# A change to a kernel

A Trainium2 kernel in raw Bass. Each change is traced through the code before it is run; then its result is given, and at the end why.

## The inputs

From the reference program:

~~~python
D_MODEL = 1024
BATCH = 1
SEQ = 512
DEPTH = 1
CTX_LEN = 256
GRID_W = 64
D_F = D_MODEL // 2
N_FG = 4
FG = D_F // N_FG
D_M = D_MODEL // 2
N_H = 4
DH = D_M // N_H
CHUNK = 64
CONV_K = 3
N_GATE_KINDS = 4
FORGET_BIAS_LO = 3.0
FORGET_BIAS_HI = 6.0
N_BRANCH = 2
N_EXPERTS = 16
CAP_FACTOR = 2
D_FF_E = D_MODEL
EPS = 1e-6
OFF_F = 0
OFF_QK = OFF_F + D_F
OFF_V = OFF_QK + 2 * D_M
OFF_O = OFF_V + D_M
OFF_G = OFF_O + D_M
OFF_BR = OFF_G + N_GATE_KINDS * N_H
IN_COLS = OFF_BR + N_BRANCH * D_MODEL
MEM_LEN = 256
CONV_DIM = 512
CONV_WIDTH = 31
FOX_HEADS = 8
FOX_HEAD_DIM = 64
FOX_DIM = FOX_HEADS * FOX_HEAD_DIM
Q_BLOCK = 128
XA_HEADS = 4
XA_HEAD_DIM = 128
XA_DIM = XA_HEADS * XA_HEAD_DIM
N_GROUPS = 4
EXPERTS_PER_GROUP = 4
N_EXPERTS_2 = N_GROUPS * EXPERTS_PER_GROUP
TOP_K = 2
EXPERT_FF = 256
SPLITS = (2 * CONV_DIM, FOX_DIM, FOX_DIM, FOX_DIM, FOX_HEADS, D_MODEL, D_MODEL)
IN_COLS_2 = sum(SPLITS)
_drawn_inputs = setup_inputs
def setup_inputs(seed=0):
    out = dict(first_inputs(seed))
    for name, value in second_inputs(seed + 1).items():
        if name != "x":
            out[name + "_2"] = value
    return out
def setup_inputs(seed=0):
    import zlib
    import numpy as np
    out = dict(_drawn_inputs(seed))
    spreads = {}
    factors = {'ctx': 2.721,
     'c_ctx': 2.727,
     'g_norm1': 3.52,
     'g_norm2': 3.233,
     'conv_dw_b_2': 3.342,
     'conv_ln_b_2': 4.357,
     'router_group_b_2': 4.934,
     'router_expert_b_2': 3.768}
    for name, (base, spread) in spreads.items():
        noise = np.random.default_rng([zlib.crc32(name.encode()), seed]).standard_normal(out[name].shape)
        drawn = base * np.exp(spread * noise) if base else spread * noise
        out[name] = __import__('jax').numpy.asarray(drawn.astype(out[name].dtype))
    for name, factor in factors.items():
        out[name] = (out[name] * factor).astype(out[name].dtype)
    return out
~~~

## The kernel

This version passes the check below. Parts that the changes do not touch are left out, as marked.

~~~python
from contextlib import ExitStack
import numpy as np
import concourse.bass as bass
from concourse import mybir
from concourse.alu_op_type import AluOpType as ALU
ACT = mybir.ActivationFunctionType
F32 = mybir.dt.float32
F32R = mybir.dt.float32r
AX_X = mybir.AxisListType.X
P = 128
T = 512
TC = 256
D = 1024
KD = D // P
TT = T // P
# ... lines 16 to 22 left out
QK_SCALE = float(P) ** -0.5
# ... lines 24 to 33 left out
W2_GLU, W2_Q, W2_K, W2_V, W2_C, W2_A = 512, 1024, 1536, 2048, 2568, 3592
E2 = NG * EPG
BLK = 32
GROUP_STEP = 4
# ... lines 38 to 43 stand in the diff
VEC["conv2d"] = 128
VEC["dw_b"], VEC["ln_g"], VEC["ln_b"] = 200, 204, 208
VEC["dw_w"] = 212
NVEC = 336
NORMS = {name: i for i, name in enumerate(["nc", "n1", "nm", "n2", "nf", "n3", "n4"])}
# ... lines 49 to 51 left out
WIDE = {name: i + 1 for i, name in enumerate(["n1", "n2", "nf", "n3", "n4"])}
# ... lines 53 to 55 left out
SEVEN_OF = {name: i for i, name in enumerate(["brB0", "brB1", "wo0", "ga0", "ga1", "w2o0"])}
QUARTER_EV = {"brB0": 0, "brB1": 11, "ga0": 22, "ga1": 33}
QUARTER_ADD = {"brB0": 0, "brB1": 3, "wo0": 6, "ga0": 20, "ga1": 23, "w2o0": 26}
SUMS_OF = {"gates": 0, "merged": 1, "gates2": 2, "merged2": 3}
def seven_done(name, which, half=1):
    return 14 * SEVEN_OF[name] + 2 * SEVEN.index(which) + half + 1
def norm_out(name, k):
    return (KD + 1) * NORMS[name] + k + 2
PRODUCT_STAGES = [
    ("cT_mm", 4), ("xT_mm", 8), ("vec_mm", 1), ("k_mm", 8), ("v_mm", 6), ("u_mm", 4), ("gate_mm", 1), ("rows_mm", 1),
    ("q_mm", 4), ("tokg_mm", 1), ("kc_mm", 2), ("o_mm", 4), ("C0_mm", 4), ("Z_mm", 4), ("fu_mm", 4), ("yf_mm", 8), ("mT_mm", 4),
# ... lines 67 to 73 stand in the diff
    ("yf_ev", 8), ("ym_ev", 8), ("htok_ev", 8), ("km_ev", 4), ("vm_ev", 2), ("hu_ready", 8), ("glu_ev", 4), ("v2_ev", 4),
    ("q2_ev", 4), ("k2_ev", 4), ("ln_sq", 4), ("c_ready", 4), ("xa_in", 8),
# ... lines 76 to 82 stand in the diff
CONST = {"ident": 0, "ones": 128, "s_le_j": 256, "s_ge_j": 384, "future": 512, "dft": 640, "iota": 896, "pick": 960, "fold": 962, "desc": 982, "column": 986, "first": 990, "thresh": 994, "both_norms": 1010, "final_norm": 1011, "eps2": 1012, "column_row": 1013}
NCONST = 1017
def constant_tables():
    i, j = np.arange(P)[:, None], np.arange(P)[None, :]
# ... lines 87 to 100 left out
    table[:, 986:990] = NQUAD * other
    table[:, 990:994] = EPG * other
    table[:, 994:1010] = BLK * np.arange(T // BLK)[None, :]
# ... lines 104 to 107 left out
    table[:, 1013:1017] = BLK * NQUAD * other
    n, m = np.arange(T // 2)[:, None], np.arange(T)[None, :]
    angle = 2 * np.pi * (n * m % T) / T
    norm = float(T * P) ** -0.5
# ... lines 112 to 114 left out
def build(nc, A, out):
    with ExitStack() as ctx:
# ... lines 117 to 119 left out
        def sem(name):
            name = next((shared for shared, stages in SHARED.items() if name in stages), name)
            if name not in sems:
                sems[name] = ctx.enter_context(nc.semaphore(name))
            return sems[name]
        def reached(name, value):
            return sem(name), value + next((stages[name] for stages in SHARED.values() if name in stages), 0)
# ... lines 127 to 132 left out
        ring = sb("weight_slots", P, NSLOT, 4096)
        xT = sb("xT", P, KD, T)
        H = sb("H", P, KD, T + TC)
        R14 = area("R14", 8192)
        R1, R2, R3, R4 = (R14[:, 2048 * i:2048 * (i + 1)] for i in range(4))
        R5 = sb("R5", P, 2064)
        R6 = area("R6", 4096)
        R7 = area("R7", 4104)
        SM = area("SM", 3072)
# ... lines 142 to 158 left out
        y_rows = nc.dram_tensor("y_rows", (P * NQUAD, D), F32, kind="Internal").ap()
        def full(a):
            return a.bitcast(F32)
        ident = const[:, 0:128]
# ... lines 163 to 171 left out
        PS = [ctx.enter_context(nc.psum_tensor(f"bank{i}", [P, 512], F32)) for i in range(8)]
# ... lines 173 to 276 left out
        for name, dims in (("log", (TT, 20)), ("gmax", (TT,)), ("gpre", (TT, 4)), ("gexp", (TT, 4)), ("key", (TT, 4)), ("top", (TT,)),
                           ("gsel", (TT, 4)), ("mix", (TT, 4, 4)), ("esel", (TT, 4)), ("emax", (TT,)), ("d", (TT, 4)), ("p", (TT, 4)),
                           ("m1", (TT, 4)), ("d2", (TT, 4)), ("m2", (TT, 4)), ("chosen", (TT, 4, 4)), ("zero", (E2,)), ("gsum", (TT,)), ("pg", (TT,)),
                           ("psum", (TT,)), ("comb", (TT, 4, 4)), ("pos", (TT, 4, 4)), ("hit", (TT, 4, 4))):
            n = int(np.prod(dims))
            a = R7[:, c:c + n]
            if name == "chosen":
                chosen_rows = R7[:, c:c + n + E2]
# ... lines 285 to 291 left out
        over = R7[:, 1024:1280].rearrange("p (e n) -> p e n", e=E2)
        begun = R7[0:1, 1280:1280 + 4 * NQUAD * E2].rearrange("p (b e) -> p b e", b=4 * NQUAD)
        nblk, ends, before, first_block = (R7[:, 2048 + E2 * i:2048 + E2 * (i + 1)] for i in range(4))
        shifts, shift = (R7[:, 2128 + NG * i:2128 + NG * (i + 1)] for i in range(2))
        room = R7[:, 2136:2137]
        expert_row = R7[0:1, 2144:2144 + 4 * NQUAD]
        expert_prev = R7[0:1, 2192:2192 + 4 * NQUAD]
        pos8 = R7[:, 2240:2248]
        pos2 = pos8.rearrange("p (a t) -> p a t", a=2)
        wt2 = tokg[:, 0:2 * TT].rearrange("p (a t) -> p a t", a=2)
        c_row = rowsB[:, :]
        cb = C0[:, :, :, :].rearrange("p a b c -> p (a b c)")[:, 0:1024].rearrange("p (e n) -> p e n", e=2)
        Pbuf = [SM[:, 0:2560], R6[:, 0:2560]]
        PT2 = R6[:, 2560:3840]
# ... lines 306 to 308 left out
        sigA = R6[:, :].rearrange("p (k t) -> p k t", k=KD)
        xa_sq = SM[:, 512:1536].rearrange("p (a n) -> p a n", a=2)
        S_BANKS = ((6, 7), (4, 5), (6, 7), (4, 5))
        tmp2 = SM[:, 0:1024].rearrange("p (a n) -> p a n", a=2)
        Px = R6[:, :].rearrange("p (h i m) -> p h i m", h=4, i=TT)
        PTx = R7[:, 0:4096].rearrange("p (h m q) -> p h m q", h=4, m=2)
# ... lines 315 to 317 left out
        h2_stage = R6[:, :].rearrange("p (t d) -> p t d", t=TT)
        column, first, thresh = (const[:, CONST[n]:CONST[n] + k] for n, k in (("column", NG), ("first", NSLOT), ("thresh", T // BLK)))
        column_row = const[:, CONST["column_row"]:CONST["column_row"] + NSLOT]
        pos_in = R7[:, 2256:2256 + 2 * TT * NSLOT].rearrange("p (a t c) -> p a t c", a=2, c=NSLOT)
        first_rows = R7[:, 3072:3072 + T].rearrange("p (t s) -> p t s", t=TT)
        second_rows = R7[:, 3584:3584 + T].rearrange("p (t s) -> p t s", t=TT)
        desc = const[:, CONST["desc"]:CONST["desc"] + 4].unsqueeze(1).broadcast_to([P, TT, 4])
        xb = [SM[:, 1024 * a:1024 * (a + 1)].rearrange("p (k s) -> p k s", k=KD) for a in range(2)]
        h_flat = H[:, :, :].rearrange("p k t -> p (k t)")
        x_flat = xT[:, :, :].rearrange("p k t -> p (k t)")
        x_tok2 = h_flat[:, 0:4096].rearrange("p (t d) -> p t d", t=TT)
        rows_in = [a[:, D * i:D * (i + 1)] for a, n in ((R5, 2), (h_flat[:, 4096:6144], 2), (x_flat, 4), (R6, 4)) for i in range(n)]
        sgb = R7[:, 0:FF]
        hb = R7[:, FF:2 * FF]
        hbT = R7[:, 2 * FF:3 * FF].rearrange("p (i s) -> p i s", i=2)
        ybuf = [R7[:, 1024 * (a + 1):1024 * (a + 2)] for a in range(2)]
        g_out = C0[:, :, :, :].rearrange("p a b c -> p (a b c)")[:, 0:D]
        ring_jk = [ring[:, i, :].rearrange("p (j k n) -> p j k n", j=2, k=KD) for i in range(NSLOT)]
        down_s = R14[:, :].rearrange("p (s n) -> p s n", s=NSLOT)
        moe_gain = small[:, 56:64]
        row_zeros = C0[:, :, :, :].rearrange("p a b c -> p (a b c)")[:, 0:D]
# ... lines 339 to 347 stand in the diff
        rec = small[:, 16:24].rearrange("p (t e) -> p t e", t=TT)
        def quarters(a):
            m, n = a.shape[1] // 2, a.shape[2] // 2
            return {"11": a[:, 0:m, 0:n], "12": a[:, 0:m, n:2 * n], "21": a[:, m:2 * m, 0:n], "22": a[:, m:2 * m, n:2 * n]}
# ... lines 352 to 356 left out
        s1, s2 = four(SM[:, 0:1024]), four(SM[:, 1024:2048])
        s1_second, s2_second = four(SM[:, 1024:2048]), four(SM[:, 2048:3072])
# ... lines 359 to 363 left out
        gate2_sums = [four(R4[:, 0:1024]), four(R4[:, 1024:2048]), gate_in2["12"], four(SM[:, 0:1024])]
# ... lines 365 to 421 left out
        moe_slots = [(R14[:, 2048:6144], sem("early_slot_arrived"), 0)]
# ... lines 423 to 436 left out
        def _(sp):
# ... lines 438 to 465 left out
            for n, (name, src, free, value) in enumerate(W):
# ... lines 467 to 471 left out
                sp.dma_start(ring[:, n % NSLOT, 0:width].rearrange("p (k n) -> p k n", k=src.shape[1]), src).then_inc(arrived[n % NSLOT], 16)
            def expert_slot(pair, i):
# ... lines 474 to 477 left out
                rows = "(q e) (p k) n -> p q e k n" if i < 8 else "(q e) (k p) n -> p q e k n"
# ... lines 479 to 502 left out
            for n, (name, src, free, value) in enumerate(W2):
# ... lines 504 to 508 left out
                sp.dma_start(ring[:, s, :].rearrange("p (k n) -> p k n", k=src.shape[1]), src).then_inc(arrived[s], 16)
            def load_half(i, half, expert, changed=None):
                name = ("expert_w_gate_2", "expert_w_up_2")[half]
                src = A[name][0].rearrange("e (p k) n -> p e k n", p=P)[:, expert, :, :]
                dst = ring_jk[i][:, half:half + 1, :, :]
                if changed is None:
                    sp.dma_start(dst, src).then_inc(sem(f"half{half}_in"), 16)
                else:
                    sp.dma_start(dst, src, cond=changed).then_inc(sem(f"half{half}_in"), 16)
# ... lines 518 to 537 left out
            sp.dma_start(g_out, A["norm_final_g_2"].rearrange("(a n) -> a n", a=1).broadcast_to([P, D])).then_inc(sem("g_out_in"), 16)
            sp.wait_ge(*reached("block_tables", 1))
# ... lines 540 to 558 left out
            for t in range(TT):
                sp.wait_ge(sem("out_ready"), t + 1)
                sp.dma_start(out[0, 128 * t:128 * (t + 1), :], out_tok[:, t, :]).then_inc(sem("out_written"), 16)
# ... lines 562 to 568 left out
        def rms_root(act, name, bank, dst):
            act.wait_ge(sem("rms_sum"), KD * NORMS[name] + KD)
            act.activation(dst, bank, ACT.Sqrt, bias=small[:, 40:41], scale=1.0 / D).then_inc(sem("rms_std"), 1)
# ... lines 572 to 584 left out
        def wide_sum(pe, name, part_bank, bank):
# ... lines 586 to 591 left out
            nc.tensor.matmul(bank[:, :], pick[:, 0:1].broadcast_to([P, P]), sum_parts, start=True, stop=True).then_inc(sem("rms_fold"), 1)
        def rms_scale(dve, name, src, dst, width, std_, rstd_, gain):
# ... lines 594 to 596 left out
            for k in range(KD):
                nc.vector.scalar_tensor_tensor(out=dst(k), in0=src(k), scalar=gain(k), in1=rstd_,
                                               op0=ALU.mult, op1=ALU.mult).then_inc(sem("rms_out"), 1)
        @block.scalar
        def _(act):
# ... lines 602 to 612 left out
            for i, name in enumerate(("c", "c_ctx")):
# ... lines 614 to 622 left out
            def thin_copy(stage, dst, bank):
                act.wait_ge(sem("thin_mm"), stage)
                act.activation(dst, bank, ACT.Copy).then_inc(sem("thin_ev"), 1)
            for j in range(8):
                act.wait_ge(sem("conv_k"), 3 * (j + 1) if j < 4 else 12 + 9 * (j - 3))
                dst, src = (kcT[:, j, :], acc[:, j % 2, 0:TC]) if j < 4 else (kT[:, j - 4, :], acc[:, j % 2, :])
                act.activation(dst, src, ACT.Silu).then_inc(sem("k_silu"), 1)
            for t in range(TA):
                act.wait_ge(*reached("v_mm", t + 1))
                dst = Vx[:, t, :, 0:128] if t < TT else Vc[:, t - TT, :, 0:128]
                act.activation(dst, PS[(4, 5, 6, 7)[t % 4]][:, :].rearrange("p (h d) -> p h d", h=NH), ACT.Copy).then_inc(sem("v_ev"), 1)
# ... lines 634 to 653 left out
            for j in range(4):
                act.wait_ge(*reached("o_mm", j + 1))
                act.activation(oT[:, j, :], PS[j][:, :], ACT.Sigmoid).then_inc(sem("o_ev"), 1)
# ... lines 657 to 663 stand in the diff
                act.activation(Z[:, t, :, :], PS[4 + t][:, :].rearrange("p (g n) -> p g n", g=NH), ACT.Copy).then_inc(sem("Z_ev"), 1)
            for g in range(4):
                act.wait_ge(*reached("fu_mm", g + 1))
# ... lines 667 to 706 left out
            def quarter_gates(name):
                dst, added = quarters(gate_out[name]), QUARTER_ADD[name]
                def partial(which, quarter):
                    for half in range(2):
                        act.wait_ge(sem("seven_mm"), seven_done(name, which, half))
                        act.activation(dst[quarter][:, half, :], bank_half(name, 0, half), ACT.Copy).then_inc(sem("quarter_ev"), 1)
                def gate(quarter, adds):
                    act.wait_ge(sem("quarter_add"), added + adds)
                    act.activation(dst[quarter], dst[quarter], ACT.Sigmoid).then_inc(sem("quarter_ev"), 1)
# ... lines 716 to 720 left out
                for half in range(2):
                    act.wait_ge(sem("seven_mm"), seven_done(name, "P4", half))
                    act.activation(dst["21"][:, half, :], bank_half(name, 0, half), ACT.Sigmoid).then_inc(sem("quarter_ev"), 1)
# ... lines 724 to 802 left out
            for name, dst, b0 in (("q2", q2, 4), ("k2", k2, 0)):
                if name == "k2":
                    log_sigmoid()
                for j in range(4):
                    act.wait_ge(*reached(*(key_done(j) if name == "k2" else ("q2_mm", j + 1))))
                    act.activation(dst[:, j, :], PS[b0 + j][:, :], ACT.Copy).then_inc(sem(f"{name}_ev"), 1)
# ... lines 809 to 903 left out
            def x_squares(j):
                half, t = j // TT, j % TT
                act.wait_ge(*reached("xtok_v", j + 1))
                if half:
                    act.wait_ge(*reached("x_sq", t + 1))
                act.activation(x_sq[:, t, :], x_tok2[:, t, 512 * half:512 * half + 512], ACT.Square, accum_out=x_ss[:, j:j + 1]).then_inc(sem("x_sq"), 1)
# ... lines 910 to 915 left out
            act.wait_ge(*reached("x_ss", 1))
            act.activation(x_std4, x_ss4, ACT.Sqrt, bias=small[:, 40:41], scale=1.0 / D).then_inc(sem("x_root"), 1)
            act.activation(small[:, 42:43], small[:, 40:41], ACT.Exp)
            def h_row(t):
                act.activation(h2_stage[:, t, :].rearrange("p (k q) -> p k q", k=KD), x_tok2[:, t, :].rearrange("p (q k) -> p k q", k=KD), ACT.Copy, scale=x_rstd4[:, t:t + 1]).then_inc(sem("h_rows"), 1)
            act.wait_ge(*reached("x_inverse", 1))
            act.wait_ge(*reached("xtok_v", 2 * TT))
# ... lines 923 to 937 left out
                if q:
                    act.wait_ge(sem("down_halves"), 2 * q)
                act.activation(hbT, PS[5][:, 0:FF].rearrange("p (i s) -> p i s", i=2), ACT.Copy).then_inc(sem("q_hidT"), 1)
# ... lines 941 to 949 stand in the diff
                    act.dma_start(by_step[q, c], ybuf[q % 2][BLK * c:BLK * (c + 1), :]).then_inc(sem(f"y_out{q % 2}"), 16)
            def load_rows(q):
                by_step = x_rows.rearrange("(c q r) d -> q c r d", c=NSLOT, q=NQUAD)
                for c in range(NSLOT):
                    act.dma_start(rows_in[q][BLK * c:BLK * (c + 1), :], by_step[q, c]).then_inc(sem(f"rows_in{q % 4}"), 16)
# ... lines 955 to 957 left out
            for q in range(NQUAD):
# ... lines 959 to 961 left out
                if q + 4 < NQUAD:
                    load_rows(q + 4)
                if q:
                    y_out(q - 1)
            hidden_turned(NQUAD - 1)
# ... lines 967 to 973 stand in the diff
        @block.vector
        def _(dve):
            nc.vector.memset(silu_c[:, :, :], 0.0).then_inc(sem("zeros_ready"), 1)
# ... lines 977 to 1023 left out
            def conv(name, j, bank, taps, width, height, tile, silu_free):
# ... lines 1025 to 1029 left out
                for i, (dy, dx) in enumerate(order):
# ... lines 1031 to 1083 left out
            for rows in (fwd, bwd):
                for c0, n in ((0, T), (T, TC)):
                    scan(rows, cum_r, lf_r, n, c0, 0.0, ALU.add, zero_r).then_inc(sem("rows_v"), 1)
# ... lines 1087 to 1097 left out
            for rows in (fwd, bwd):
                scan(rows, Mrow, a_r, T, 0, m0[rows], ALU.max, a_r).then_inc(sem("rows_v"), 1)
# ... lines 1100 to 1177 left out
            def input_sums(of, src, dst, which=(0, 1, 2, 3)):
                n = 4 * SUMS_OF[of]
                for i in which:
# ... lines 1181 to 1190 left out
                    nc.vector.tensor_tensor(dst[i], a, b, ALU.subtract).then_inc(sem("input_sum"), 1)
# ... lines 1192 to 1205 left out
            def quarter_sums(name, s2, between, blend=None, at_end=None):
                dst, ev = quarters(gate_out[name]), QUARTER_EV[name]
                def add(quarter, i, which, copies):
                    dve.wait_ge(sem("seven_mm"), seven_done(name, which))
                    dve.wait_ge(sem("quarter_ev"), ev + copies)
                    nc.vector.tensor_tensor(dst[quarter], dst[quarter], bank_pair(name, i), ALU.add).then_inc(sem("quarter_add"), 1)
# ... lines 1212 to 1234 left out
            def quarter_residual(name, s2, gain, done):
                x, n = quarters(xT[:, 0:4, :]), QUARTER_ADD[name]
                def add(quarter, i, which, after=0):
                    for half in range(2):
                        j = half + (2 if quarter[0] == "2" else 0)
                        dst = x[quarter][:, half, :]
# ... lines 1241 to 1281 left out
            nc.vector.memset(R7[:, 0:3584], 0.0).then_inc(sem("r_zero"), 1)
# ... lines 1283 to 1287 left out
            nc.vector.tensor_tensor(logit, lg, lmax.unsqueeze(2).broadcast_to([P, TT, NE]), ALU.subtract).then_inc(sem("aff_v"), 1)
# ... lines 1289 to 1293 left out
            nc.vector.tensor_tensor(aff[:, :, 0:NE], logit, linv.unsqueeze(2).broadcast_to([P, TT, NE]), ALU.mult).then_inc(sem("aff_v"), 1)
# ... lines 1295 to 1303 left out
            nc.vector.tensor_scalar(taken, work, -1.0, None, ALU.is_equal).then_inc(sem("top_v"), 1)
# ... lines 1305 to 1313 left out
            nc.vector.tensor_tensor(wsmall[:, :, 40:60], wsmall[:, :, 40:60], v("moe", 0, KD).unsqueeze(2).broadcast_to([P, KD, 20]), ALU.mult).then_inc(sem("router_w"), 1)
            def pick_slots(pair):
                nc.vector.tensor_tensor(selc, iota.unsqueeze(1).unsqueeze(1).broadcast_to([P, TT, 2, CAP]),
                                        slot_t[:, :, bass.ds(pair * 2, 2)].unsqueeze(3).broadcast_to([P, TT, 2, CAP]), ALU.is_equal).then_inc(sem("sel_v"), 1)
            def weigh_slots(pair):
                nc.vector.tensor_tensor(gc, selc, aff[:, :, bass.ds(pair * 2, 2)].unsqueeze(3).broadcast_to([P, TT, 2, CAP]), ALU.mult).then_inc(sem("gc_v"), 1)
# ... lines 1320 to 1517 left out
            def x_turned_whole(j):
                half, t = j // TT, j % TT
                dve.wait_ge(sem("xtok_mm"), j + 1)
                nc.vector.tensor_copy(x_tok2[:, t, 512 * half:512 * half + 512], PS[4 + t][:, :]).then_inc(sem("xtok_v"), 1)
# ... lines 1522 to 1529 left out
            nc.vector.tensor_tensor(x_ss4, x_ss[:, 0:TT], x_ss[:, TT:2 * TT], ALU.add).then_inc(sem("x_ss"), 1)
            dve.wait_ge(*reached("x_root", 1))
            nc.vector.reciprocal(x_rstd4, x_std4).then_inc(sem("x_inverse"), 1)
            dve.wait_ge(*reached("x_inverse", 1))
            chain = [0]
            def step(ins):
                chain[0] += 1
                ins.then_inc(sem("g_v"), 1)
                dve.wait_ge(sem("g_v"), chain[0])
            def tt(o, a, b, op):
                step(nc.vector.tensor_tensor(o, a, b, op))
# ... lines 1541 to 1571 left out
            tt(rt["chosen"], over_groups(rt["gsel"]), in_groups(rt["m1"]), ALU.mult)
            dve.sem_inc(sem("chosen"), 1)
            dve.wait_ge(*reached("rank_mm", 1))
            tt(over, thresh.unsqueeze(1).broadcast_to([P, E2, T // BLK]), PS[2][:, 64:64 + E2].unsqueeze(2).broadcast_to([P, E2, T // BLK]), ALU.is_lt)
            step(nc.vector.reduce_sum(nblk, over, AX_X))
            step(nc.vector.tensor_tensor_scan(ends, nblk, zero16, 0.0, ALU.add, ALU.add))
            tt(before, ends, nblk, ALU.subtract)
            tt(shifts, column, before[:, 0:E2:EPG], ALU.subtract)
            step(nc.vector.tensor_tensor_scan(shift, shifts, shifts, 0.0, ALU.max, ALU.max))
            step(nc.vector.tensor_scalar(room, ends[:, E2 - 1:E2], -1.0, float(4 * NQUAD), ALU.mult, ALU.add))
            step(nc.vector.tensor_scalar(shift, shift, room, None, ALU.min))
            tt(first_block.rearrange("p (g j) -> p g j", g=NG), before.rearrange("p (g j) -> p g j", g=NG), shift.unsqueeze(2).broadcast_to([P, NG, EPG]), ALU.add)
            pos = rt["pos"].rearrange("p t g j -> p t (g j)")
            step(nc.vector.scalar_tensor_tensor(out=pos, in0=first_block.unsqueeze(1).broadcast_to([P, TT, E2]), scalar=float(BLK),
                                                in1=PS[2][:, 0:64].rearrange("p (t e) -> p t e", t=TT), op0=ALU.mult, op1=ALU.add))
            tt(rt["pos"], rt["pos"], rt["chosen"], ALU.mult)
            step(nc.vector.reduce_max(pos2[:, 0, :], pos, AX_X))
            nc.vector.tensor_scalar(token_slot[:, 0:TT], pos2[:, 0, :], -1.0, 0.0, ALU.add, ALU.max).then_inc(sem("token_slots"), 1)
            step(nc.vector.reduce_sum(pos2[:, 1, :], pos, AX_X))
            tt(pos2[:, 1, :], pos2[:, 1, :], pos2[:, 0, :], ALU.subtract)
            nc.vector.tensor_scalar(token_slot[:, TT:2 * TT], pos2[:, 1, :], -1.0, 0.0, ALU.add, ALU.max).then_inc(sem("token_slots"), 1)
            step(nc.vector.tensor_tensor(pos_in, pos2.unsqueeze(3).broadcast_to([P, 2, TT, NSLOT]),
                                         column_row.unsqueeze(1).unsqueeze(1).broadcast_to([P, 2, TT, NSLOT]), ALU.subtract))
            in_block = iota[:, 0:BLK].unsqueeze(1).unsqueeze(1).broadcast_to([P, TT, NSLOT, BLK])
            for a, rows in enumerate((first_rows, second_rows)):
                nc.vector.tensor_tensor(rows.rearrange("p t (c r) -> p t c r", c=NSLOT), in_block, pos_in[:, a, :, :].unsqueeze(3).broadcast_to([P, TT, NSLOT, BLK]),
                                        ALU.is_equal).then_inc(sem("first_hits"), 1)
            dve.wait_ge(*reached("first_hits", 2))
            nc.vector.tensor_tensor(first_rows, first_rows, second_rows, ALU.add).then_inc(sem("first_hits"), 1)
            by_column = expert_prev.rearrange("a (c q) -> a c q", c=NSLOT)
            step(nc.vector.tensor_copy(by_column[:, :, 0], first[0:1, :]))
            tt(begun, iota[0:1, 0:4 * NQUAD].unsqueeze(2).broadcast_to([1, 4 * NQUAD, E2]), first_block[0:1, :].unsqueeze(1).broadcast_to([1, 4 * NQUAD, E2]), ALU.is_gt)
            step(nc.vector.reduce_sum(expert_row, begun, AX_X))
            step(nc.vector.tensor_scalar(expert_row, expert_row, -1.0, None, ALU.add))
            step(nc.vector.tensor_copy(by_column[:, :, 1:NQUAD], expert_row.rearrange("a (c q) -> a c q", c=NSLOT)[:, :, 0:NQUAD - 1]))
            step(nc.vector.tensor_copy(block_expert[:, :], expert_row))
            nc.vector.tensor_tensor(expert_change[:, :], expert_row, expert_prev, ALU.not_equal).then_inc(sem("block_tables"), 1)
            dve.wait_ge(sem("g_s"), 2)
            step(nc.vector.reduce_sum(rt["gsum"], rt["gexp"], AX_X))
            step(nc.vector.reciprocal(rt["pg"], rt["gsum"]))
            tt(rt["p"], rt["p"], rt["m1"], ALU.mult)
            step(nc.vector.reduce_sum(rt["psum"], rt["p"], AX_X))
            step(nc.vector.reciprocal(rt["psum"], rt["psum"]))
            tt(rt["psum"], rt["psum"], rt["pg"], ALU.mult)
            tt(rt["p"], rt["p"], last4(rt["psum"]), ALU.mult)
            tt(rt["comb"], over_groups(rt["gsel"]), in_groups(rt["p"]), ALU.mult)
            for a in range(2):
                hit = rt["hit"].rearrange("p t g j -> p t (g j)")
                tt(hit, pos, pos2[:, a, :].unsqueeze(2).broadcast_to([P, TT, E2]), ALU.is_equal)
                tt(rt["hit"], rt["hit"], rt["comb"], ALU.mult)
                step(nc.vector.reduce_sum(wt2[:, a, :], hit, AX_X))
            def x_turned(q):
                for i in range(2):
                    dve.wait_ge(sem("q_turn_x"), 2 * q + i + 1)
                    if q >= 2:
                        dve.wait_ge(sem("gate_up_halves"), 2 * (q - 1))
                    nc.vector.tensor_tensor(xb[q % 2][:, 4 * i:4 * i + 4, :], PS[i][:, :].rearrange("p (k s) -> p k s", k=4),
                                            moe_gain[:, 4 * i:4 * i + 4].unsqueeze(2).broadcast_to([P, 4, P]), ALU.mult).then_inc(sem("q_xb"), 1)
            def hidden(q):
                dve.wait_ge(sem("b_silu"), q + 1)
                if q:
# ... lines 1633 to 1644 stand in the diff
                    if a == 0:
                        dve.wait_ge(sem(f"y_in{t}"), 16 * 2)
                    else:
                        dve.wait_ge(*reached("out_sum", 2 * t + 1))
                    nc.vector.scalar_tensor_tensor(out=x_tok2[:, t, :], in0=y_in[a][:, t, :], scalar=wt2[:, a, t:t + 1], in1=x_tok2[:, t, :],
                                                   op0=ALU.mult, op1=ALU.add).then_inc(sem("out_sum"), 1)
            def scale_out(t):
                dve.wait_ge(sem("out_root"), t + 1)
                nc.vector.reciprocal(out_rstd[:, t:t + 1], out_std[:, t:t + 1]).then_inc(sem("out_inverse"), 1)
# ... lines 1654 to 1661 stand in the diff
        @block.gpsimd
        def _(pool):
            nc.gpsimd.memset(wsmall[:, :, 60:72], 0.0).then_inc(sem("zeros_by_pool"), 1)
            nc.gpsimd.memset(row_zeros, 0.0).then_inc(sem("zeros_by_pool"), 1)
            pool.wait_ge(sem("zeros_by_pool"), 2)
# ... lines 1667 to 1673 stand in the diff
                    pool.wait_ge(*reached("h_rows", t + 1))
# ... lines 1675 to 1681 stand in the diff
        @block.tensor
        def _(pe):
            freed = {}
# ... lines 1685 to 1689 left out
            def product(dst, pairs):
                for i, (lhsT, rhs) in enumerate(pairs):
                    ins = nc.tensor.matmul(dst, lhsT, rhs, start=(i == 0), stop=(i == len(pairs) - 1))
# ... lines 1693 to 1695 left out
            for j in range(4):
                b = take(4 + j, "cT_ev", j + 1)
                for i in range(4):
                    k, t = 2 * j + i // 2, i % 2
                    ins = nc.tensor.transpose(b[:, 128 * i:128 * (i + 1)], c_tok[:, t, 128 * k:128 * (k + 1)], ident)
# ... lines 1701 to 1703 left out
            for k in range(KD):
                b = take(k % 4, "xT_ev", k + 1)
                for t in range(TT):
                    ins = nc.tensor.transpose(b[:, 128 * t:128 * (t + 1)], x_tok[:, t, 128 * k:128 * (k + 1)], ident)
# ... lines 1708 to 1710 left out
            for i, (n, c) in enumerate(((128, 0), (84, 128), (124, 212))):
                ins = nc.tensor.transpose(b[:, c:c + n], vpack[0:n, i, :], ident[0:n, 0:n])
# ... lines 1713 to 1867 left out
            for h in range(NH):
                for e in range(2):
                    b = take(e, "mb_ev", 2 * h + e + 1)
                    r = 32 * e + h
                    nc.tensor.matmul(b[:, :], ident[0:36, r:r + 1].broadcast_to([36, 128]), Mrow[:, :], start=True, stop=True).then_inc(sem("mb_mm"), 1)
# ... lines 1873 to 2096 left out
            for k in range(KD):
# ... lines 2098 to 2104 left out
                if k == 6:
                    pe.wait_ge(sem("rms_part"), WIDE["n3"])
                    nc.tensor.matmul(take(4, "rms_std", NORMS["nf"] + 1)[:, :], both_norms.broadcast_to([P, P]), sum_parts, start=True, stop=True).then_inc(sem("rms_fold"), 1)
                    nc.tensor.matmul(take(6, "rms_std", NORMS["n3"] + 1)[:, :], final_norm.broadcast_to([P, P]), sum_parts, start=True, stop=True).then_inc(sem("rms_fold"), 1)
# ... lines 2109 to 2142 left out
            def decays(hp):
                for e in range(2):
                    b = take(6 + e, "cb_ev", 2 * hp + e + 1)
                    h = 2 * hp + e
                    nc.tensor.matmul(b[:, :], ident[0:FOX_H, h:h + 1].broadcast_to([FOX_H, 128]), c_row[0:FOX_H, :], start=True, stop=True).then_inc(sem("cb_mm"), 1)
# ... lines 2148 to 2251 left out
            nc.tensor.matmul(take(4, "rms_std", NORMS["n4"] + 1)[:, :], pick[:, 0:1].broadcast_to([P, P]), sum_parts, start=True, stop=True).then_inc(sem("rms_fold"), 1)
# ... lines 2253 to 2288 left out
            pe.wait_ge(*reached("chosen", 1))
            pe.wait_ge(sem("x4"), KD)
            b = take(2, "token_slots", 2)
            chosen = rt["chosen"].rearrange("p t g j -> p t (g j)")
            pe.wait_ge(sem("r_zero"), 4)
            nc.tensor.matmul(b[:, 0:E2 * (TT + 1)], const[:, CONST["s_le_j"]:CONST["s_le_j"] + P], chosen_rows, start=True, stop=False)
            for t in range(TT):
                n = TT - t
                ins = nc.tensor.matmul(b[:, E2 * (t + 1):E2 * (TT + 1)].rearrange("p (n e) -> p n e", n=n), ones, chosen[:, t:t + 1, :].broadcast_to([P, n, E2]),
                                       start=False, stop=(t == TT - 1))
            ins.then_inc(sem("rank_mm"), 1)
            def pick_rows():
                pe.wait_ge(*reached("h_rows", TT))
                pe.wait_ge(*reached("first_hits", 3))
                for i in range(2):
# ... lines 2304 to 2306 left out
                    ins.then_inc(sem("q_turn_x"), 1)
            def turn_rows(q):
                pe.wait_ge(sem(f"rows_in{q % 4}"), 16 * NSLOT * (q // 4 + (1 if q % 4 else 0)))
                for i in range(2):
                    if q:
                        pe.wait_ge(sem("q_xb"), 2 * (q - 1) + i + 1)
                    for k in range(4):
                        c = 128 * (4 * i + k)
                        ins = nc.tensor.transpose(PS[i][:, 128 * k:128 * (k + 1)], rows_in[q][:, c:c + 128], ident)
                    ins.then_inc(sem("q_turn_x"), 1)
            def turn_hidden(q):
# ... lines 2318 to 2320 left out
                for f in range(2):
                    ins = nc.tensor.transpose(PS[5][:, 128 * f:128 * (f + 1)], hb[:, 128 * f:128 * (f + 1)], ident)
                ins.then_inc(sem("q_turn_h"), 1)
            def gate_up(q, half):
                pe.wait_ge(sem(f"half{half}_in"), 16 * (4 * (q + 2) - 1))
                n = slice(FF * half, FF * half + FF)
                for k in range(KD):
                    for i in range(4):
                        r = slice(BLK * i, BLK * (i + 1))
                        ins = nc.tensor.matmul(PS[2 + q % 2][r, n], xb[q % 2][:, k, r], ring_jk[i][:, half, k, :],
                                               start=(k == 0), stop=(k == KD - 1), tile_position=(0, BLK * i))
                ins.then_inc(sem("gate_up_halves"), 1)
            def down(q):
                pe.wait_ge(sem("down_in"), 16 * (4 * (q + 2) - 1))
                pe.wait_ge(sem("q_hidT"), q + 1)
                if q:
                    pe.wait_ge(sem("q_y"), 2 * q)
                for half in range(2):
                    for f in range(2):
                        c = 1024 * f + 512 * half
                        for i in range(4):
# ... lines 2342 to 2347 stand in the diff
            for q in range(NQUAD):
                pe.wait_ge(sem("q_xb"), 2 * (q + 1))
                if q >= 2:
                    pe.wait_ge(sem("q_hid"), q - 1)
                gate_up(q, 0)
                if q:
                    turn_hidden(q - 1)
# ... lines 2355 to 2364 stand in the diff
    nc = bacc.Bacc("TRN2", target_bir_lowering=False, num_devices=1)
    sent = {name: np.ascontiguousarray(a) for name, a in inputs.items()}
    sent["consts"], sent["dft"] = constant_tables()
    arrays, A = {}, {}
# ... lines 2369 to 2375 left out
~~~

## The check

Each version is built for the chip and then run in the instruction-level simulator with its race detector on. The run must end, and the outputs must be finite and agree with the reference within bounds. A version can fail by a data race, a semaphore race, a deadlock, NaN or inf, wrong values, a read of memory that it has not written, or a refusal by the build. The simulator fills memory that was never written with NaN and refuses most reads of bytes that still belong to an earlier tile. The race detector takes semaphore waits and drains, with what follows from them, as order. Queue order serves between TensorE's matmuls and transposes, except in the row-tile case below; on another engine it does not order a compute instruction's write after an earlier compute instruction's read, whatever the distance. It also counts as data races, when nothing orders them, two engines on one PSUM bank and 32-partition quadrant, reads included; two matmuls from different row tiles of one tiling mode into one bank and quadrant; and two Pool instructions in which different Q7 cores both read or both write the same 16 partitions, the cores being counted from each operand's start partition. A wait on an engine's compute instruction covers its earlier compute instructions. Most reads of SBUF or PSUM bytes last written under another tensor's name are refused, padding included.

## Change 1, to the kernel above

~~~diff
--- before.py
+++ after.py
@@ -38,6 +38,7 @@
 EXPERT_STEP = 11
 NQUAD = -(-((2 * T + E2 * (BLK - 1)) // BLK) // 4)
 NSLOT = 4
+LATE = (NQUAD - 2, NQUAD - 1)
 VEC = {name: KD * i for i, name in enumerate(
     ["c", "c_ctx", "g_norm1", "g_norm2", "g_final", "mix", "xa", "mem", "moe", "final2"])}
 VEC["b_ada"] = 80
@@ -67,7 +68,7 @@
     ("ym_mm", 8), ("wo_mm", 4), ("logit_mm", 1), ("htok_mm", 8), ("affT_mm", 1), ("km_mm", 4), ("vm_mm", 2),
     ("slotT_mm", 1), ("glu_mm", 2), ("a_mm", 2), ("glu2_mm", 1), ("a2_mm", 1), ("glu3_mm", 1), ("a3_mm", 1), ("v2_mm", 4), ("q2_mm", 4), ("f_mm", 1), ("k2_mm", 2), ("fT_mm", 1), ("k2b_mm", 1), ("lnm_mm", 1),
     ("k2c_mm", 1), ("pw_mm", 8), ("ab_mm", 8), ("w2o_mm", 4), ("xo_mm", 8), ("rl_mm", 1),
-    ("rank_mm", 1),
+    ("rank_mm", 1), ("late_mm", 2), ("join_mm", 8),
 ]
 COPY_STAGES = [
     ("xT_ev", 8), ("k_silu", 8), ("v_ev", 6), ("u_ev", 4), ("gate_s", 3), ("rows_s", 3), ("q_silu", 4), ("o_ev", 4), ("C0_ev", 4), ("Z_ev", 4), ("fu_ev", 4),
@@ -76,7 +77,7 @@
     ("x_sq", 8), ("x_root", 1), ("h_rows", 4),
 ]
 VECTOR_STAGES = [("gains1", 2), ("u_fold", 12), ("kw_ev", 16), ("gains2", 1), ("aff_v", 5), ("gain_both", 1), ("router_w", 1), ("glu_s", 2), ("a_s", 2), ("f_v", 5), ("c_v", 1),
-                 ("xtok_v", 8), ("x_ss", 1), ("x_inverse", 1), ("chosen", 1), ("token_slots", 2), ("first_hits", 3), ("block_tables", 1), ("out_sum", 8)]
+                 ("xtok_v", 8), ("x_ss", 1), ("x_inverse", 1), ("chosen", 1), ("token_slots", 2), ("first_hits", 3), ("block_tables", 1), ("late_hits", 2), ("late_rows", 2), ("out_sum", 16)]
 def bases(stages):
     return {name: sum(n for _, n in stages[:i]) for i, (name, _) in enumerate(stages)}
 SHARED = {"product_done": bases(PRODUCT_STAGES), "copy_done": bases(COPY_STAGES), "vector_done": bases(VECTOR_STAGES)}
@@ -339,9 +340,13 @@
         x_sq = SM[:, 1024:3072].rearrange("p (t n) -> p t n", t=TT)
         x_ss = tokg[:, 40:48]
         x_ss4, x_std4, x_rstd4 = (tokg[:, 48 + TT * i:48 + TT * (i + 1)] for i in range(3))
-        y_in = [ring[:, a, :].rearrange("p (t d) -> p t d", t=TT) for a in range(2)]
+        y_in = [a.rearrange("p (t d) -> p t d", t=TT) for a in (x_flat, R6[:, :])]
+        late_hits = [R7[:, 3072 + T * i:3072 + T * (i + 1)].rearrange("p (t s) -> p t s", t=TT) for i in range(2)]
+        late_other = SM[:, 2048:2048 + T].rearrange("p (t s) -> p t s", t=TT)
+        late_rows = [SM[:, 2048 + T * i:2048 + T * (i + 1)] for i in range(2)]
+        late_pos = R7[:, 2288:2288 + 2 * TT * NSLOT].rearrange("p (a t c) -> p a t c", a=2, c=NSLOT)
         last_sq = SM[:, 0:1024]
-        out_tok = R7[:, 0:4096].rearrange("p (t d) -> p t d", t=TT)
+        out_tok = R14[:, 0:4096].rearrange("p (t d) -> p t d", t=TT)
         out_ss = tokg[:, 16:16 + TT]
         out_std = tokg[:, 24:24 + TT]
         out_rstd = tokg[:, 32:32 + TT]
@@ -657,7 +662,7 @@
             for h in range(NH):
                 act.wait_ge(*reached("C0_mm", h + 1))
                 if h == 0:
-                    act.wait_ge(sem("rows_blank"), 16 * NQUAD)
+                    act.wait_ge(sem("rows_blank"), 16 * (NQUAD + NSLOT))
                 act.activation(C0[:, :, h, :], PS[2 + h % 2][:, 0:258].rearrange("p (e d) -> p e d", e=2), ACT.Copy).then_inc(sem("C0_ev"), 1)
             for t in range(4):
                 act.wait_ge(*reached("Z_mm", t + 1))
@@ -941,9 +946,13 @@
             def y_out(q):
                 if q >= 2:
                     act.wait_ge(sem(f"y_out{q % 2}"), 16 * NSLOT * (q // 2))
+                if q == 1:
+                    act.wait_ge(*reached("late_hits", 2))
                 for half in range(2):
                     act.wait_ge(sem("down_halves"), 2 * q + half + 1)
                     act.activation(ybuf[q % 2][:, 512 * half:512 * (half + 1)], PS[6 + half][:, :], ACT.Copy).then_inc(sem("q_y"), 1)
+                if q in LATE:
+                    return
                 act.wait_ge(sem("q_y"), 2 * (q + 1))
                 by_step = y_rows.rearrange("(c q r) d -> q c r d", c=NSLOT, q=NQUAD)
                 for c in range(NSLOT):
@@ -967,7 +976,7 @@
             y_out(NQUAD - 1)
             act.activation(small[:, 43:44], small[:, 40:41], ACT.Sqrt)
             for t in range(TT):
-                act.wait_ge(*reached("out_sum", 2 * t + 2))
+                act.wait_ge(*reached("out_sum", 2 * TT + 2 * t + 2))
                 act.activation(last_sq, x_tok2[:, t, :], ACT.Square, accum_out=out_ss[:, t:t + 1]).then_inc(sem("out_sq"), 1)
                 act.wait_ge(sem("out_sq"), t + 1)
                 act.activation(out_std[:, t:t + 1], out_ss[:, t:t + 1], ACT.Sqrt, bias=small[:, 40:41], scale=1.0 / D).then_inc(sem("out_root"), 1)
@@ -1633,12 +1642,25 @@
                     dve.wait_ge(sem("q_turn_h"), q)
                 nc.vector.tensor_tensor(hb.rearrange("p (f m) -> p m f", f=2), sgb.rearrange("p (m f) -> p m f", f=2),
                                         PS[2 + q % 2][:, FF:2 * FF].rearrange("p (m f) -> p m f", f=2), ALU.mult).then_inc(sem("q_hid"), 1)
+            def late_weights(i):
+                step(nc.vector.tensor_scalar(late_pos, pos_in, -float(BLK * LATE[i]), None, ALU.add))
+                for a, rows in enumerate((late_hits[i], late_other)):
+                    step(nc.vector.tensor_tensor(rows.rearrange("p t (c r) -> p t c r", c=NSLOT), in_block, late_pos[:, a, :, :].unsqueeze(3).broadcast_to([P, TT, NSLOT, BLK]),
+                                                 ALU.is_equal))
+                    tt(rows, rows, wt2[:, a, :].unsqueeze(2).broadcast_to([P, TT, P]), ALU.mult)
+                nc.vector.tensor_tensor(late_hits[i], late_hits[i], late_other, ALU.add).then_inc(sem("late_hits"), 1)
             dve.wait_ge(sem("moe_gain_in"), 16)
             x_turned(0)
             for q in range(NQUAD):
                 if q + 1 < NQUAD:
                     x_turned(q + 1)
                 hidden(q)
+                if q == 0:
+                    for i in range(2):
+                        late_weights(i)
+                if q in (3, 4):
+                    dve.wait_ge(*reached("late_mm", q - 2))
+                    nc.vector.tensor_copy(late_rows[q - 3], PS[4][:, :]).then_inc(sem("late_rows"), 1)
             dve.wait_ge(sem("g_out_in"), 16)
             def add_experts(t):
                 for a in range(2):
@@ -1654,8 +1676,16 @@
                 dve.wait_ge(sem("out_inverse"), t + 1)
                 nc.vector.scalar_tensor_tensor(out=out_tok[:, t, :], in0=x_tok2[:, t, :], scalar=out_rstd[:, t:t + 1], in1=g_out,
                                                op0=ALU.mult, op1=ALU.mult).then_inc(sem("out_ready"), 1)
+            def add_late(t):
+                dve.wait_ge(*reached("out_sum", 2 * t + 2))
+                for half in range(2):
+                    dst = x_tok2[:, t, 512 * half:512 * (half + 1)]
+                    dve.wait_ge(*reached("join_mm", 2 * t + half + 1))
+                    nc.vector.tensor_tensor(dst, dst, PS[2 * t + half][:, :], ALU.add).then_inc(sem("out_sum"), 1)
             for t in range(TT):
                 add_experts(t)
+            for t in range(TT):
+                add_late(t)
                 if t:
                     scale_out(t - 1)
             scale_out(TT - 1)
@@ -1667,7 +1697,10 @@
             pool.wait_ge(sem("h_ready"), 2 * KD)
             for q in range(NQUAD):
                 nc.gpsimd.dma_start(x_rows[P * q:P * (q + 1), :], row_zeros).then_inc(sem("rows_blank"), 16)
-            pool.wait_ge(sem("rows_blank"), 16 * NQUAD)
+            late_part = y_rows.rearrange("(c q r) d -> c (q r) d", c=NSLOT, q=NQUAD)
+            for c in range(NSLOT):
+                nc.gpsimd.dma_start(late_part[c, BLK * LATE[0]:BLK * NQUAD, :], row_zeros[0:2 * BLK, :]).then_inc(sem("rows_blank"), 16)
+            pool.wait_ge(sem("rows_blank"), 16 * (NQUAD + NSLOT))
             for a in range(2):
                 pool.wait_ge(*reached("token_slots", a + 1))
                 for t in range(TT):
@@ -1675,7 +1708,8 @@
                     nc.gpsimd.indirect_dma_start(x_rows, bass.IndirectOffsetOnAxis(ap=token_slot[:, TT * a + t:TT * a + t + 1], axis=0),
                                                  h2_stage[:, t, :], None).then_inc(sem("rows_out"), 16)
             for a in range(2):
-                pool.wait_ge(sem(f"y_out{a}"), 16 * NSLOT * (NQUAD // 2))
+                pool.wait_ge(sem(f"y_out{a}"), 16 * NSLOT * (LATE[0] // 2))
+            pool.wait_ge(sem("q_turn_x"), 2 * NQUAD)
             for t in range(TT):
                 for a in range(2):
                     nc.gpsimd.indirect_dma_start(y_in[a][:, t, :], None, y_rows, bass.IndirectOffsetOnAxis(ap=token_slot[:, TT * a + t:TT * a + t + 1], axis=0)).then_inc(sem(f"y_in{t}"), 16)
@@ -2342,6 +2376,19 @@
                             r = slice(BLK * i, BLK * (i + 1))
                             ins = nc.tensor.matmul(PS[6 + half][r, :], hbT[:, f, r], down_s[:, i, c:c + 512], start=(f == 0), stop=(f == 1), tile_position=(0, BLK * i))
                     ins.then_inc(sem("down_halves"), 1)
+            def turn_late(i):
+                pe.wait_ge(*reached("late_hits", 2))
+                if i:
+                    pe.wait_ge(*reached("late_rows", i))
+                for t in range(TT):
+                    ins = nc.tensor.transpose(PS[4][:, 128 * t:128 * (t + 1)], late_hits[i][:, t, :], ident)
+                ins.then_inc(sem("late_mm"), 1)
+            def join(i, t):
+                for half in range(2):
+                    ins = nc.tensor.matmul(PS[2 * t + half][:, :], late_rows[i][:, 128 * t:128 * (t + 1)], ybuf[LATE[i] % 2][:, 512 * half:512 * (half + 1)],
+                                           start=(i == 0), stop=(i == 1))
+                    if i == 1:
+                        ins.then_inc(sem("join_mm"), 1)
             for name, value in (("xtok_v", 2 * TT), ("x_sq", 2 * TT), ("thin_ev", 5), ("g_v", 2), ("token_slots", 2)):
                 pe.wait_ge(*reached(name, value))
             pick_rows()
@@ -2355,10 +2402,23 @@
                 gate_up(q, 1)
                 if q + 1 < NQUAD:
                     turn_rows(q + 1)
+                if q in (3, 4):
+                    turn_late(q - 3)
                 if q:
                     down(q - 1)
             turn_hidden(NQUAD - 1)
+            pe.wait_ge(*reached("late_rows", 2))
+            pe.wait_ge(sem("q_xb"), 2 * NQUAD)
+            pe.wait_ge(sem("q_y"), 2 * (LATE[0] + 1))
+            join(0, 0)
             down(NQUAD - 1)
+            join(0, 1)
+            pe.wait_ge(sem("q_y"), 2 * NQUAD)
+            join(1, 0)
+            join(1, 1)
+            for t in (2, 3):
+                for i in range(2):
+                    join(i, t)
 def kernel(**inputs):
     import concourse.bacc as bacc
     from concourse.bass_utils import run_bass_kernel_spmd
~~~

### Trace

1. The hunks, in order.
- `LATE` is the last two quads. `NQUAD`: 1520//32 = 47, (-47)//4 = -12, so 12; `LATE` = (10, 11).
- Stage tables: `late_mm` 2 and `join_mm` 8 after `rank_mm`; `late_hits` 2 and `late_rows` 2 before `out_sum`, which becomes 16.
- Views: `y_in` moves from `ring` to `x_flat` and R6; `late_hits` R7 3072:4096; `late_other` SM 2048:2560; `late_rows` SM 2048:3072; `late_pos` R7 2288:2320; `out_tok` from R7 to R14 0:4096.
- ACT: `rows_blank` wait 16*16; `y_out(1)` waits for `late_hits`; quads 10 and 11 are not stored; `out_sum` wait shifts by 8.
- DVE: `late_weights`, copies of PS[4], `add_late`.
- Pool: four zero stores into `y_rows`, new waits before the gathers.
- PE: `turn_late` on PS[4], `join` on all eight banks.

2. Stage counts. `turn_late` runs at q = 3 and 4, so `late_mm` gets 2, after `rank_mm`. Only `join(1, t)` increments, two halves for four t: 8, in order t = 0, 1, 2, 3, matching `2 * t + half + 1`. On DVE, `block_tables` precedes `late_hits` (2 at q = 0), `late_rows` (q = 3 and 4), then 8 from `add_experts` and 8 from `add_late`. Table order equals program order, and each counter has one engine.

3. Position arithmetic. Is `late_pos` offset by one? `begun` counts `iota > first_block` and subtracts 1, and `token_slot` subtracts 1 from `pos2`, so positions are 1-based and `iota` must start at 1. `pos_in` is pos - 384c. Subtracting 320 or 352 leaves 1..32 exactly for quads 10 or 11 of slot c. The hit index 32c + r is the `ybuf` partition, as `ybuf[q % 2][BLK * c:...]` confirms. The arithmetic is right.

4. `late_weights` internals. Each product goes through `step`, which waits on `g_v`. The last add has only `late_hits`. Can trip i = 1 overwrite `late_other` while that add reads it? Trip 1 starts with `step(... late_pos ...)`; its wait covers earlier DVE instructions, the add included, before `late_other` is rewritten. The `late_pos` readers of trip 0 were stepped too. `wt2` was written by stepped `reduce_sum`. Shapes are [P, 4, 4, 32] against a broadcast `late_pos` slice, the form of `first_rows`.

5. R7 overlap. `late_hits[0]` takes the bytes of `first_rows`, read by PE in `pick_rows`. `x_turned(0)` waits for `q_turn_x` 1 and 2, the increments of `pick_rows`, before `late_weights`. `second_rows` was last read by the DVE add that made `first_hits` 3, on which `pick_rows` waited, so the same chain orders it. `ybuf[1]` = 2048:3072 covers `pos_in` and `late_pos`; `if q == 1: act.wait_ge(*reached("late_hits", 2))` puts its first write after both readers. `ybuf[0]` = 1024:2048, `sgb`, `hb`, `hbT` stop short of the late tables, and `out_tok` has left R7.

6. SM overlap. `xb` is 0:2048. `late_rows[0]` shares bytes with `late_other`; it is written at q = 3 after `late_mm` 1, and `turn_late(0)` waited for `late_hits` 2. Earlier, ACT wrote `x_sq` in 1024:3072; `x_ss4` on DVE adds the accumulator outputs of those squares, and `x_root` follows. The wait for `x_sq` before that add is in left-out lines 1522 to 1529, but the add's operands come from those instructions. `last_sq` 0:1024 stays clear of `late_rows`.

7. Middle trips, for deadlock. PE at q = 3: `gate_up(3, 0)`, `turn_hidden(2)`, `gate_up(3, 1)`, `turn_rows(4)`, `turn_late(0)`, `down(2)`. DVE at q = 3: `x_turned(4)`, `hidden(3)`, then wait for `late_mm` 1. All its needs are issued before `turn_late(0)`, which needs only `late_hits` from q = 0. At q = 4 `turn_late(1)` needs `late_rows` 1, which DVE gives without anything from PE after `turn_late(0)`. ACT in `y_out(1)` needs DVE's q = 0 work, which needs `hidden(0)` and `x_turned(1)` only. No cycle.

8. PS[4]. Its previous printed readers are the `xtok_v` copies, and PE waits for `xtok_v` 8 before `pick_rows`. `hbT` uses PS[5]. `turn_late(1)` waits for the copy of `turn_late(0)`. Transposes use `ident`, giving [s, token], which is the lhsT that `join` wants.

9. The tail on PE. `turn_hidden(11)`; `late_rows` 2; `q_xb` 24 (x_turned 0..11) frees PS[0] and PS[1]; `q_y` 22 means `ybuf[0]` holds quad 10. `join(0, 0)` opens PS[0], PS[1]. `down(11)` waits for `q_hidT` 12, so PS[5] is read out. `join(0, 1)` writes PS[2], PS[3]: their readers are the silu and `hidden`; `turn_hidden(11)` transposes the `hb` of `hidden(11)`, whose wait sits in lines 2318 to 2320 left out, and `q_hidT` 12 follows that transpose anyway. `q_y` 24 frees PS[6], PS[7] and fills `ybuf[1]`. Then `join(1, 0)`, `join(1, 1)`, and t = 2, 3 on banks 4 to 7, PS[4] freed by `late_rows` 2.
Could an open group lose its has_written bits? The Trainium skill's PSUM page says `first_mm` clears the whole bank; between `join(0, t)` and `join(1, t)` nothing else writes that bank. The `join` matmuls use K = 128 and the `down` tiles are at row 0, so no second row tile.

10. ACT in the tail. `y_out(10)` waits for 16*4*5 = 320 on `y_out0`: stores of quads 0, 2, 4, 6, 8. `y_out(11)` waits for 320 on `y_out1`. No increments follow. Pool waits for 16*4*(10//2) = 320 on each, the full totals. `q_y` still rises by 2 in late quads because `return` follows the activations.

11. Gather destinations. `rows_in` 4 to 7 are `x_flat`, 8 to 11 are R6. Pool waits for `q_turn_x` 24: 2 from `pick_rows`, 22 from `turn_rows(1..11)`. Thus all transposes have read, and each had waited for its row loads. Sizes are 4096 each, and x itself lives in `x_tok2`, `h_flat` 0:4096.

12. Never-written DRAM. A token whose slot is in quad 10 or 11 is gathered from `y_rows` rows no longer stored. `late_part[c, 320:384, :]` gets 64 zero rows for each c, so the gather reads 0 and `join` supplies the value once. Pool waits for all 16 stores, 256. `row_zeros` is in C0, and the ACT wait before overwriting C0 is raised to the same 256. Unused rows of late quads are blanked in `x_rows`, so `ybuf` is finite where the hits are 0.

13. `out_tok` in R14 covers `down_s` slots 0 and 1. `scale_out(0)` follows `add_late(1)`, which waits for `join_mm` 4, after `down(11)` on PE. That matmul had waited for `down_in` 16*51; the loader is partly left out, but a load after the last `down` would have no reader.

14. Final adds. `add_late(t)` waits for `out_sum` 2t + 2 and its bank's `join_mm`; it has one PSUM operand and writes half a row. ACT waits for 8 + 2t + 2, both halves of t. `scale_out(t - 1)` waits for `out_root` t, which needs only `add_late(t - 1)`. DVE reads a closed bank while PE is in other banks.

15. Every step closes. The riskiest new access is the gather into `x_flat` and R6, closed by `pool.wait_ge(sem("q_turn_x"), 2 * NQUAD)`; next is the reuse of the gate/up banks by `join(0, 1)`, closed by the wait for `hidden(11)` in `turn_hidden(11)`. The forecast is a pass, with small doubt left for the unprinted lines.

Verdict before the run: it passes the check (chance of passing: 86 in 100).

### Result

The version passed the check. It also gave the right result on a Trainium2 chip.

## Why change 1 passed

A near version failed with a data race:

~~~text
RaceCondition: Single-core race (core 0)
WRITE(R7) without proper synchronization with prior op READ(R7) which is PE instruction #4325, but this WRITE is only synchronized with PE instructions through #4324.
Prior Instruction I-10230 :  PE Matmult out=[dt.float32@bank6_set:[[512, 128], [1, 512]]] in=[dt.float32@R7_set+1024:[[4104, 128], [1, 512]], dt.float32@SM_set+2432:[[3072, 128], [1, 128]]] start_tensor_calc=True stop_tensor_calc=False tile_size=(128, 128) tile_position=(0, 0) 
[cut]
~~~

From that version to this one:

~~~diff
--- before.py
+++ after.py
@@ -347,5 +347,5 @@
         late_pos = R7[:, 2288:2288 + 2 * TT * NSLOT].rearrange("p (a t c) -> p a t c", a=2, c=NSLOT)
         last_sq = SM[:, 0:1024]
-        out_tok = R7[:, 0:4096].rearrange("p (t d) -> p t d", t=TT)
+        out_tok = R14[:, 0:4096].rearrange("p (t d) -> p t d", t=TT)
         out_ss = tokg[:, 16:16 + TT]
         out_std = tokg[:, 24:24 + TT]
~~~

The place most easily broken is the output tile. `scale_out` runs while PE is still joining the late quads, and the joins read `ybuf` in R7. The line that keeps this right is `out_tok = R14[:, 0:4096]`.

The near version had `out_tok = R7[:, 0:4096]`, so `out_tok[:, 1, :]` was R7 1024:2048, which is `ybuf[0]`. The message's read is bank6, R7+1024 and SM+2432 with start True. That is `join(0, 3)`, half 0: PS[6], `ybuf[0]`, and `late_rows[0]` at 2048 + 128*3. The writer is not named; likely it is `scale_out(1)`. It follows `add_late(2)`, whose last wait is `join_mm` 6, given by the matmul of `join(1, 2)`, half 1. `join(0, 3)` comes next on PE, which fits "only synchronized with PE instructions through #4324" against a read at #4325.

In R14 the tile covers `down_s` slots 0 and 1, last read by `down(NQUAD - 1)`. `scale_out(0)` follows `add_late(1)`, which waits for `join_mm` 4. Those joins stand after that `down` on PE. The deciding rule is the check's: a wait on an engine's compute instruction covers its earlier compute instructions, not a later one.

The trace in hindsight. The forecast was right. Step 13 decided it: `join_mm` 4 follows `down(11)`, so R14 is free of readers. Step 5 noted that `out_tok` left R7, but no step set `scale_out` against the `ybuf` reads of later joins, which is what the near version broke.

Recounted: `NQUAD` 12, `rows_blank` 256, `y_out` 320 on each semaphore, `q_turn_x` 24, `down_in` 16*51.

Steps 6, 9 and 13 leaned partly on left-out lines (the `x_sq` wait, the `hb` wait, the down loader), and step 3 inferred that `iota` starts at 1. The passing check and the right result on the chip settle these for the runs made.

To carry over. When a final stage is made to overlap matmuls that still read a work buffer, compare each output slice's bytes with the operands of matmuls issued after the one its wait covers. A wait for one tile's product does not cover the next tile's reads.
